# Finer loading of the first modulation units, earlier weight splits at the start, and residual adds shared between the Vector engine and GpSimd at the layer boundaries

A Trainium2 kernel in raw Bass, reviewed for correctness before it was run.

## The reference

~~~python
import math
import jax, jax.numpy as jnp
from jax import lax
import numpy as np
D_MODEL = 1024
BATCH = 1
SEQ = 1024
DEPTH = 2
N_A_LAYERS = DEPTH // 2
N_B_LAYERS = DEPTH - N_A_LAYERS
RET_HEADS = 4
RET_QK_DIM = D_MODEL // RET_HEADS
RET_V_DIM = 2 * D_MODEL // RET_HEADS
RET_CHUNK = 128
ROPE_BASE = 10000.0
SWA_HEADS = 16
SWA_KV_HEADS = 4
SWA_GROUP = SWA_HEADS // SWA_KV_HEADS
SWA_HEAD_DIM = 64
WINDOW = 128
BLOCK = WINDOW
REL_BUCKETS = 32
REL_MAX_DIST = 128
D_FF = 2816
CONV_WIDTH = 3
NORM_EPS = 1e-6
kernel_name = "yoco_retention_swa_sink_hybrid"
def rmsnorm(x, g):
    x32 = x.astype(jnp.float32)
    y = x32 * lax.rsqrt(jnp.mean(x32 * x32, axis=-1, keepdims=True) + NORM_EPS)
    return (y * g.astype(jnp.float32)).astype(x.dtype)
def adaln_in(x, g, shift, scale):
    return rmsnorm(x, g) * (1 + scale[:, None, :]) + shift[:, None, :]
def rotary(x, pos):
    d = x.shape[-1]
    half = d // 2
    inv = ROPE_BASE ** (-jnp.arange(half, dtype=jnp.float32) / half)
    ang = pos.astype(jnp.float32)[:, None] * inv[None, :]
    cos = jnp.cos(ang)[None, :, None, :]
    sin = jnp.sin(ang)[None, :, None, :]
    x32 = x.astype(jnp.float32)
    x1, x2 = x32[..., :half], x32[..., half:]
    return jnp.concatenate([x1 * cos - x2 * sin, x2 * cos + x1 * sin], axis=-1)
def retention(h, w_in, w_out):
    B, S, _ = h.shape
    H, dk, dv, C = RET_HEADS, RET_QK_DIM, RET_V_DIM, RET_CHUNK
    NC = S // C
    proj = h @ w_in
    q, k, v, g = jnp.split(proj, [H * dk, 2 * H * dk, 2 * H * dk + H * dv], axis=-1)
    pos = jnp.arange(S)
    q = rotary(q.reshape(B, S, H, dk), pos)
    k = rotary(k.reshape(B, S, H, dk), pos) * (dk ** -0.5)
    v = v.reshape(B, S, H, dv).astype(jnp.float32)
    def to_chunks(t):
        return t.reshape(B, NC, C, H, t.shape[-1]).transpose(1, 0, 3, 2, 4)
    log_gamma = jnp.log(1.0 - 2.0 ** (-5.0 - jnp.arange(H, dtype=jnp.float32)))
    idx = jnp.arange(C, dtype=jnp.float32)
    diff = idx[:, None] - idx[None, :]
    dmask = jnp.where(diff[None] >= 0, jnp.exp(jnp.maximum(diff, 0.0)[None] * log_gamma[:, None, None]), 0.0)
    xi = jnp.exp((idx[None, :] + 1.0) * log_gamma[:, None])
    zeta = jnp.exp((C - 1.0 - idx[None, :]) * log_gamma[:, None])
    g_chunk = jnp.exp(C * log_gamma)
    def step(R, qkv):
        qc, kc, vc = qkv
        s = jnp.einsum('bhqd,bhkd->bhqk', qc, kc) * dmask[None]
        inner = jnp.einsum('bhqk,bhkv->bhqv', s, vc)
        cross = jnp.einsum('bhqd,bhdv->bhqv', qc, R) * xi[None, :, :, None]
        R_new = R * g_chunk[None, :, None, None] + jnp.einsum('bhkd,bhkv->bhdv', kc, vc * zeta[None, :, :, None])
        return R_new, inner + cross
    R0 = jnp.zeros((B, H, dk, dv), jnp.float32)
    _, o = lax.scan(step, R0, (to_chunks(q), to_chunks(k), to_chunks(v)))
    o = o.transpose(1, 0, 3, 2, 4).reshape(B, S, H, dv)
    mu = jnp.mean(o, axis=-1, keepdims=True)
    var = jnp.mean(jnp.square(o - mu), axis=-1, keepdims=True)
    o = ((o - mu) * lax.rsqrt(var + NORM_EPS)).reshape(B, S, H * dv).astype(h.dtype)
    return (jax.nn.silu(g) * o) @ w_out
def shared_kv(x, g, shift, scale, w_kv):
    B, S, _ = x.shape
    NB = S // BLOCK
    h = adaln_in(x, g, shift, scale)
    k, v = jnp.split(h @ w_kv, 2, axis=-1)
    def band(t):
        t = t.reshape(B, S, SWA_KV_HEADS, SWA_HEAD_DIM)
        t = jnp.pad(t, ((0, 0), (BLOCK, 0), (0, 0), (0, 0)))
        tb = t.reshape(B, NB + 1, BLOCK, SWA_KV_HEADS, SWA_HEAD_DIM)
        return jnp.concatenate([tb[:, :-1], tb[:, 1:]], axis=2)
    return band(k), band(v)
def rel_bias_band(table):
    i = jnp.arange(BLOCK)[:, None]
    j = jnp.arange(2 * BLOCK)[None, :]
    dist = i + BLOCK - j
    n = jnp.maximum(dist, 0)
    max_exact = REL_BUCKETS // 2
    large = max_exact + (jnp.log(jnp.maximum(n, 1).astype(jnp.float32) / max_exact)
                         / math.log(REL_MAX_DIST / max_exact) * (REL_BUCKETS - max_exact)).astype(jnp.int32)
    large = jnp.minimum(large, REL_BUCKETS - 1)
    bucket = jnp.where(n < max_exact, n, large)
    bias = table[bucket].astype(jnp.float32)
    bias = bias.transpose(2, 0, 1).reshape(SWA_KV_HEADS, SWA_GROUP, BLOCK, 2 * BLOCK)
    win = (dist >= 0) & (dist < WINDOW)
    return bias, win
def swa_sink_attention(h, w_q, w_o, sinks, k_band, v_band, bias, mask):
    B, S, _ = h.shape
    NB = S // BLOCK
    q = (h @ w_q).reshape(B, NB, BLOCK, SWA_KV_HEADS, SWA_GROUP, SWA_HEAD_DIM)
    s = jnp.einsum('bnqhgd,bnkhd->bnhgqk', q, k_band).astype(jnp.float32) * (SWA_HEAD_DIM ** -0.5)
    s = s + bias[None, None]
    s = jnp.where(mask[None, :, None, None], s, -jnp.inf)
    sink = sinks.astype(jnp.float32).reshape(SWA_KV_HEADS, SWA_GROUP)[None, None, :, :, None, None]
    m = jnp.maximum(jnp.max(s, axis=-1, keepdims=True), sink)
    e = jnp.exp(s - m)
    p = e / (jnp.sum(e, axis=-1, keepdims=True) + jnp.exp(sink - m))
    o = jnp.einsum('bnhgqk,bnkhd->bnqhgd', p.astype(v_band.dtype), v_band)
    return o.reshape(B, S, SWA_HEADS * SWA_HEAD_DIM) @ w_o
def conv_ffn(h, w_up, conv_w, conv_b, w_down):
    S = h.shape[1]
    u = h @ w_up
    u_pad = jnp.pad(u, ((0, 0), (CONV_WIDTH - 1, 0), (0, 0)))
    uc = conv_b + sum(conv_w[j] * u_pad[:, j:j + S] for j in range(CONV_WIDTH))
    gate, val = jnp.split(uc, 2, axis=-1)
    return (jax.nn.silu(gate) * val) @ w_down
def setup_inputs(seed: int = 0) -> dict:
    key = jax.random.key(seed)
    ks = jax.random.split(key, 24)
    D, F = D_MODEL, D_FF
    nrm = lambda k, shape, s: jax.random.normal(k, shape, jnp.float32) * s
    ret_in_cols = 2 * RET_HEADS * RET_QK_DIM + 2 * RET_HEADS * RET_V_DIM
    return {
        "x": nrm(ks[0], (BATCH, SEQ, D), 1.0),
        "c": nrm(ks[1], (BATCH, D), 1.0),
        "norm_g": 1.0 + nrm(ks[2], (DEPTH, 4, D), 0.05),
        "ada_w": nrm(ks[3], (DEPTH, D, 6 * D), 0.1 * D ** -0.5),
        "ada_b": nrm(ks[4], (DEPTH, 6 * D), 0.01),
        "ret_w_in": nrm(ks[5], (N_A_LAYERS, D, ret_in_cols), D ** -0.5),
        "ret_w_out": nrm(ks[6], (N_A_LAYERS, RET_HEADS * RET_V_DIM, D), (RET_HEADS * RET_V_DIM) ** -0.5),
        "kv_norm_g": 1.0 + nrm(ks[7], (D,), 0.05),
        "kv_ada_w": nrm(ks[8], (D, 2 * D), 0.1 * D ** -0.5),
        "kv_ada_b": nrm(ks[9], (2 * D,), 0.01),
        "kv_w": nrm(ks[10], (D, 2 * SWA_KV_HEADS * SWA_HEAD_DIM), D ** -0.5),
        "swa_w_q": nrm(ks[11], (N_B_LAYERS, D, SWA_HEADS * SWA_HEAD_DIM), D ** -0.5),
        "swa_w_o": nrm(ks[12], (N_B_LAYERS, SWA_HEADS * SWA_HEAD_DIM, D), (SWA_HEADS * SWA_HEAD_DIM) ** -0.5),
        "swa_sinks": nrm(ks[13], (N_B_LAYERS, SWA_HEADS), 0.5),
        "rel_bias": nrm(ks[14], (REL_BUCKETS, SWA_HEADS), 0.5),
        "ffn_w_up": nrm(ks[15], (DEPTH, D, 2 * F), D ** -0.5),
        "ffn_conv_w": nrm(ks[16], (DEPTH, CONV_WIDTH, 2 * F), CONV_WIDTH ** -0.5),
        "ffn_conv_b": nrm(ks[17], (DEPTH, 2 * F), 0.01),
        "ffn_w_down": nrm(ks[18], (DEPTH, F, D), F ** -0.5),
    }
def reference(x, c, norm_g, ada_w, ada_b, ret_w_in, ret_w_out, kv_norm_g, kv_ada_w, kv_ada_b, kv_w,
              swa_w_q, swa_w_o, swa_sinks, rel_bias, ffn_w_up, ffn_conv_w, ffn_conv_b, ffn_w_down):
    S = x.shape[1]
    NB = S // BLOCK
    c_act = jax.nn.silu(c)
    bias, win = rel_bias_band(rel_bias)
    kpos = jnp.arange(NB)[:, None] * BLOCK - BLOCK + jnp.arange(2 * BLOCK)[None, :]
    mask = win[None] & (kpos >= 0)[:, None, :]
    k_band = None
    v_band = None
    for l in range(DEPTH):
        mod = c_act @ ada_w[l] + ada_b[l]
        sh_m, sc_m, gt_m, sh_f, sc_f, gt_f = jnp.split(mod, 6, axis=-1)
        h = adaln_in(x, norm_g[l, 0], sh_m, sc_m)
        if l < N_A_LAYERS:
            y = retention(h, ret_w_in[l], ret_w_out[l])
        else:
            i = l - N_A_LAYERS
            y = swa_sink_attention(h, swa_w_q[i], swa_w_o[i], swa_sinks[i], k_band, v_band, bias, mask)
        x = x + (1 + gt_m)[:, None, :] * rmsnorm(y, norm_g[l, 1])
        h = adaln_in(x, norm_g[l, 2], sh_f, sc_f)
        y = conv_ffn(h, ffn_w_up[l], ffn_conv_w[l], ffn_conv_b[l], ffn_w_down[l])
        x = x + (1 + gt_f)[:, None, :] * rmsnorm(y, norm_g[l, 3])
        if l == N_A_LAYERS - 1:
            kv_mod = c_act @ kv_ada_w + kv_ada_b
            kv_shift, kv_scale = jnp.split(kv_mod, 2, axis=-1)
            k_band, v_band = shared_kv(x, kv_norm_g, kv_shift, kv_scale, kv_w)
    return x
_drawn_inputs = setup_inputs
def setup_inputs(seed=0):
    import zlib
    import numpy as np
    out = dict(_drawn_inputs(seed))
    spreads = {}
    factors = {'swa_sinks': 8.0, 'ffn_conv_b': 4.106}
    for name, (base, spread) in spreads.items():
        noise = np.random.default_rng([zlib.crc32(name.encode()), seed]).standard_normal(out[name].shape)
        drawn = base * np.exp(spread * noise) if base else spread * noise
        out[name] = __import__('jax').numpy.asarray(drawn.astype(out[name].dtype))
    for name, factor in factors.items():
        out[name] = (out[name] * factor).astype(out[name].dtype)
    return out
~~~

## The kernel before

This version passed the check below.

Parts that the change does not touch are left out, as marked.

~~~python
import math
from contextlib import ExitStack
import numpy as np
import concourse.bass as bass
from concourse import mybir
F32 = mybir.dt.float32
F32R = mybir.dt.float32r
ACT = mybir.ActivationFunctionType
ALU = mybir.AluOpType
AX = mybir.AxisListType
P = 128
D = 1024
S = 1024
KT = D // P
TT = S // P
HALF = 512
RH = 4
DK = D // RH
DV = 2 * D // RH
CH = 128
NC = S // CH
QH = 16
KVH = 4
HD = 64
BLK = 128
NB = S // BLK
FF = 2816
FT = FF // P
NG = FT // 2
EPS = 1e-6
NEG = -1e30
NVEC = 14
M_SH_M0, M_SC_M0, M_GT_M0, M_SH_F0, M_SC_F0, M_GT_F0, M_SH_KV, M_SC_KV = range(8)
M_SH_M1, M_SC_M1, M_GT_M1, M_SH_F1, M_SC_F1, M_GT_F1 = range(8, 14)
RET_SLOTS = 16
RET_UPS = 8
RET_ENTRIES = RET_SLOTS + 3 * KT
FFN_SLOTS = 6 * NG
KV_SLOTS = 4
SWA_SLOTS = 4
N_FFN0 = RET_SLOTS * RH
N_KV = N_FFN0 + FFN_SLOTS
N_SWA = N_KV + KV_SLOTS
N_FFN1 = N_SWA + SWA_SLOTS * KVH
N_SLOTS = N_FFN1 + FFN_SLOTS
U_FFN0 = RET_UPS * RH
U_KV = U_FFN0 + 4 * NG
U_SWA = U_KV + KV_SLOTS
U_FFN1 = U_SWA + 2 * KVH
ADA_UNITS = {0: 4, 1: 4, 6: 8, 7: 4, 8: 4}
RET_LOCAL = [j + sum(n for a, n in ADA_UNITS.items() if a < j) for j in range(RET_SLOTS)]
RET_FIRST = 3
D_FFN0 = 8 * RH
D_SWA = D_FFN0 + 2 * NG
D_FFN1 = D_SWA + 2 * KVH
N_FIRST = 2 * KT
E_LATER = (NVEC - 2) * KT
N_ENTRIES = N_SLOTS + E_LATER
C_ADAB = 0
C_NORM = C_ADAB + NVEC * KT
C_KVN = C_NORM + 8 * KT
C_CW = C_KVN + KT
C_CB = C_CW + 2 * 3 * 2 * FT
N_COLS = C_CB + 2 * 2 * FT
T_XI = 0
T_GINV = T_XI + RH * CH
T_ZETA = T_GINV + RH
T_GC = T_ZETA + RH
T_TRI = T_GC + RH
T_ID = T_TRI + CH
T_ONES = T_ID + P
N_TAB = T_ONES + P
BODY_UPS = (0, 1, 2, 3, 6, 7, 8, 9)
ML = 384
def trunk(nc, x_in, c_d, cols_d, first_d, stream_d, sinks_d, rel_d, rope_d, tab_d, hot_d, out):
    x_mid = [nc.dram_tensor(f"x_mid{i}", (S, D), F32).ap() for i in range(3)]
    k_dram = nc.dram_tensor("k_dram", (2 * P, S), F32).ap()
    bias_dram = nc.dram_tensor("bias_dram", (QH, P * ML), F32).ap()
    ctx = ExitStack()
    with ctx:
        offset = [nc.sbuf_base + (-nc.sbuf_base) % 32]
        def put(name, cols, dt=F32, at=None):
            where = offset[0] if at is None else at
            t = nc.alloc_sbuf_tensor_at(name, [P, cols], dt, offset=where)
            if at is None:
                offset[0] += 4 * cols + (-4 * cols) % 32
            return t, where
        h_t, h_at = put("H_hi", KT * S, F32R)
        H_hi = h_t.ap().rearrange("p (k s) -> p k s", k=KT)
        H_lo = put("H_lo", KT * S, F32R)[0].ap().rearrange("p (k s) -> p k s", k=KT)
        first = put("first", N_FIRST * 1024, at=h_at)[0].ap().rearrange("p (e c) -> p e c", e=N_FIRST)
        y_acc = put("y_acc", TT * D)[0].ap().rearrange("p (t d) -> p t d", t=TT)
        g_t, g_at = put("G_hi", 4 * S, F32R)
        G_hi = g_t.ap().rearrange("p (f s) -> p f s", f=4)
        G_lo = put("G_lo", 4 * S, F32R)[0].ap().rearrange("p (f s) -> p f s", f=4)
        qk = put("qk", 4 * S, at=g_at)[0].ap().rearrange("p (f s) -> p f s", f=4)
        turned = put("turned", 2 * 1024, at=g_at + 4 * 2 * S)[0].ap().rearrange("p (r c) -> p r c", r=2)
        raw = put("raw", 2 * 1024)[0].ap().rearrange("p (r c) -> p r c", r=2)
        W_hi = put("W_hi", 2 * 1024, F32R)[0].ap().rearrange("p (r c) -> p r c", r=2)
        W_lo = put("W_lo", 2 * 1024, F32R)[0].ap().rearrange("p (r c) -> p r c", r=2)
        scr = put("scratch", 4 * 1024)[0].ap().rearrange("p (f s) -> p f s", f=4)
        state = put("state", 2 * 1024)[0].ap().rearrange("p (r c) -> p r c", r=2)
        cols = put("cols", N_COLS)[0].ap()
# ... lines 104 to 128 left out
        rel = put("rel", QH)[0].ap()
        hot = put("hot", ML)[0].ap()
        brow = put("brow", ML)[0].ap()
        assert offset[0] <= nc.sbuf_usable_end, offset[0]
        tri = tab[:, T_TRI:T_TRI + CH]
        ident = tab[:, T_ID:T_ID + P]
        ones = tab[:, T_ONES:T_ONES + P]
        pows = small[:, 0:1]
        bn6 = small[:, 8:14]
        mv = small[:, 16:20].rearrange("p (r c) -> p r c", r=2)
        ve = small[:, 20:22]
        rv = small[:, 22:24]
        ps = ctx.enter_context(nc.psum_tensor("ps", [P, 8 * 512], F32))
        def bank(b, n=1):
            return ps[:, 512 * b:512 * (b + n)]
        def sem(name):
            return ctx.enter_context(nc.semaphore(name))
        landed = [sem("landed0"), sem("landed1")]
        first_in = [sem(f"first_in{i}") for i in range(4)]
        first_sum = sem("first_sum")
        used = sem("used")
        w_hi = sem("w_hi")
        slot_done = sem("slot_done")
        u_free = sem("u_free")
        d_ready, d_free = sem("d_ready"), sem("d_free")
        consts, tabs_in, apart = sem("consts"), sem("tabs_in"), sem("apart")
        rope_in = sem("rope_in")
        dve, rd_link, mx_link = sem("dve"), sem("rd_link"), sem("mx_link")
        a_bn, conv_mid = sem("a_bn"), sem("conv_mid")
        ada_out = sem("ada_out")
        y_zero = sem("y_zero")
        x_first = [sem(f"x_first{t}") for t in range(TT)]
        x_in_sem = [sem(f"x_in{i}") for i in range(4)]
        x_out_sem = [sem(f"x_out{i}") for i in range(4)]
        b_diag, b_row, b_gate = sem("b_diag"), sem("b_row"), sem("b_gate")
        b_sq, b_ms, b_rs, b_y, b_x, b_xn = (sem(n) for n in ("b_sq", "b_ms", "b_rs", "b_y", "b_x", "b_xn"))
        t_ready, h_tmp, h_hi, h_lo = sem("t_ready"), sem("h_tmp"), sem("h_hi"), sem("h_lo")
        rot_add, k_rot = sem("rot_add"), sem("k_rot")
        a_kt, a_kv, a_s, a_m = (sem(n) for n in ("a_kt", "a_kv", "a_s", "a_m"))
        a_r, a_R, a_o, a_mv, a_ve, a_rs = (sem(n) for n in ("a_r", "a_R", "a_o", "a_mv", "a_ve", "a_rs"))
        a_on, a_ot, a_oe = (sem(n) for n in ("a_on", "a_ot", "a_oe"))
        g_sg, g_mul, g_hi, g_lo = (sem(n) for n in ("g_sg", "g_mul", "g_hi", "g_lo"))
        c_init = sem("c_init")
        kv_out, kv_vt, kv_vtok = sem("kv_out"), sem("kv_vt"), sem("kv_vtok")
        kd_in, bias_in, vg_in, ns_in = (sem(n) for n in ("kd_in", "bias_in", "vg_in", "ns_in"))
        r_set, r_in, r_mm, r_row, r_out = (sem(n) for n in ("r_set", "r_in", "r_mm", "r_row", "r_out"))
        s_qk, s_add, s_mx, s_ex = (sem(n) for n in ("s_qk", "s_add", "s_mx", "s_ex"))
        s_rd, s_p, s_pt, s_tp = (sem(n) for n in ("s_rd", "s_p", "s_pt", "s_tp"))
        s_pv, s_oh, s_ol = (sem(n) for n in ("s_pv", "s_oh", "s_ol"))
        stream = stream_d.rearrange("e p c -> p e c")
        first_units = first_d.rearrange("e p c -> p e c")
        bias_rows = bass.AP(bias_dram.tensor, P - 1, [[P * ML, QH], [ML - 1, P], [1, 2 * BLK]])
        def column(where, k):
            return cols[:, where + k:where + k + 1]
        def norm_at(layer, i):
            return C_NORM + (layer * 4 + i) * KT
        BOUNDARIES = [
            (None, None, x_in, None, norm_at(0, 0), M_SC_M0, M_SH_M0),
            (norm_at(0, 1), M_GT_M0, x_in, x_mid[0], norm_at(0, 2), M_SC_F0, M_SH_F0),
            (norm_at(0, 3), M_GT_F0, x_mid[0], x_mid[1], C_KVN, M_SC_KV, M_SH_KV),
            (norm_at(1, 1), M_GT_M1, x_mid[1], x_mid[2], norm_at(1, 2), M_SC_F1, M_SH_F1),
            (norm_at(1, 3), M_GT_F1, x_mid[2], out, None, None, None),
        ]
        SQ_BEFORE = [0, TT, 3 * TT, 5 * TT, 7 * TT]
        def squares_done(b, of_x, t):
            if b in (0, 4):
                return SQ_BEFORE[b] + t + 1
            if of_x:
                return SQ_BEFORE[b] + min(2 * t + 4, TT + t + 1)
            return SQ_BEFORE[b] + t + 1 + max(0, t - 2)
        def turn_counts(turn):
            return 2 * KT * turn
        def piece_landed(base, per, i, local):
            r = (base + local) % 2
            return r, 8 * per * i + 16 * ((base + local - r) // 2 + 1)
        LAST_TILES = [(0, 0), (1, 0), (0, 1), (1, 1)] + [(t, half) for t in range(2, TT) for half in range(2)]
        TILES_WITH = [1 + LAST_TILES.index((t, 1)) for t in range(TT)]
        v_tok = scr.rearrange("p r c -> p (r c)").rearrange("p (c v) -> p c v", c=NC)
        head_out = v_tok.rearrange("p c (f s) -> p f c s", f=4)
        modded = state.rearrange("p r (q c) -> p (r q) c", q=2)
        block = ctx.enter_context(nc.Block())
        @block.sync
        def _(sp):
            for t in range(4):
                sp.dma_start(y_acc[:, t, :], x_in[P * t:P * (t + 1), :]).then_inc(x_first[t], 16)
            for i in range(4):
                part = slice(N_FIRST // 4 * i, N_FIRST // 4 * (i + 1))
                sp.dma_start(first[:, part, :], first_units[:, part, :]).then_inc(first_in[i], 16)
            for e in range(2):
                sp.dma_start(raw[:, e, :], stream[:, e, :]).then_inc(landed[e], 16)
            for t in range(4, TT):
                sp.dma_start(y_acc[:, t, :], x_in[P * t:P * (t + 1), :]).then_inc(x_first[t], 16)
            sp.dma_start(rope, rope_d).then_inc(rope_in, 16)
            with sp.Fori(1, N_ENTRIES // 2) as i:
                for r in range(2):
                    sp.wait_ge(used, 2 * i + (r - 1))
                    sp.dma_start(raw[:, r:r + 1, :], stream[:, bass.ds(2 * i + r, 1), :]).then_inc(landed[r], 16)
        @block.tensor
        def _(pe):
            def weights(w, parts):
                return (W_hi[:, w, :].rearrange("p (k f) -> p k f", k=parts),
                        W_lo[:, w, :].rearrange("p (k f) -> p k f", k=parts))
            def up_part(j, half, k):
                wh, wl = weights(j % 2, KT)
                o = bank(2 * (j % 2) + half)
                tok = slice(HALF * half, HALF * (half + 1))
                nc.tensor.matmul(o, wh[:, k, :], H_hi[:, k, tok], start=(k == 0), stop=False)
                nc.tensor.matmul(o, wh[:, k, :], H_lo[:, k, tok], start=False, stop=False)
                return nc.tensor.matmul(o, wl[:, k, :], H_hi[:, k, tok], start=False, stop=(k == KT - 1))
            def up_ready(piece, u):
                pe.wait_ge(used, piece + 1)
# ... lines 240 to 246 left out
            def down_slot(piece, dslot, w, f0, acts_hi=G_hi, acts_lo=G_lo):
                pe.wait_ge(used, piece + 1)
                wh, wl = weights(w, 2)
                for t in range(TT):
                    pe.wait_ge(d_free, TT * dslot + (t + 1))
                    o = bank(4 + t % 2)
                    tok = slice(P * t, P * (t + 1))
                    for f in range(2):
                        nc.tensor.matmul(o, acts_hi[:, f0 + f, tok], wh[:, f, :], start=(f == 0), stop=False)
# ... lines 256 to 258 left out
            def turn(number, i, xn_base):
# ... lines 260 to 264 left out
                for t in range(4):
                    last = nc.tensor.transpose(bank(6 + k % 2)[:, P * t:P * (t + 1)],
                                               y_acc[:, 4 * half + t, P * k:P * (k + 1)], ident)
                last.then_inc(t_ready, 1)
            def first_pair(piece, u, number, b):
# ... lines 270 to 310 left out
            first_pair(0, 0, 0, 0)
            def retention_chunk(h, c, part):
                tok = slice(CH * c, CH * (c + 1))
                if part == "turn":
# ... lines 315 to 526 left out
        def _(act):
            def split(n, piece, w):
                r, value = piece
                act.wait_ge(landed[r], value)
                act.wait_ge(slot_done, n + 1)
                nc.scalar.activation(W_hi[:, w, :], raw[:, r, :], ACT.Copy).then_inc(w_hi, 1)
            def sum_squares(b, of_x, t):
                count = squares_done(b, of_x, t)
                if count > 1:
                    act.wait_ge(b_sq, count - 1)
                src, col = (scr[:, t % 4, :] if b > 0 else y_acc[:, t, :], TT + t) if of_x else (y_acc[:, t, :], t)
                nc.scalar.activation(bank(4 if of_x and t >= 6 else 2, 2), src, ACT.Square,
                                     accum_out=ssq[:, col:col + 1]).then_inc(b_sq, 1)
            def load_x(b, t):
                act.dma_start(scr[:, t % 4, :],
                              BOUNDARIES[b][2][P * t:P * (t + 1), :]).then_inc(x_in_sem[t % 4], 16)
            def load_next(b, old):
                act.wait_ge(x_out_sem[old], 16 * (2 * (b - 1) + 1))
                if BOUNDARIES[b][4] is not None:
                    act.wait_ge(b_xn, TT * b + old + 1)
                load_x(b, old + 4)
            def normalise(b, t):
                act.wait_ge(b_rs, squares_done(b, True, t))
                nc.scalar.activation(y_acc[:, t, :], scr[:, t % 4, :] if b > 0 else y_acc[:, t, :], ACT.Copy,
                                     scale=rs[:, TT + t:TT + t + 1]).then_inc(b_xn, 1)
            def turn_hi(number, units):
# ... lines 553 to 557 left out
            def boundary(b, number, n, piece, d_slots, g_count):
                _, _, _, x_new, norm_g, _, _ = BOUNDARIES[b]
                def next_split(m):
                    split(n + m, piece_landed(piece + m, 0, 0, 0), m % 2)
                if b != 3:
                    next_split(1)
                act.wait_ge(g_lo, g_count)
                for t in range(4):
                    load_x(b, t)
                act.wait_ge(b_row, b)
                nc.scalar.activation(gate_sb[:, 0, :], bank(0, 2), ACT.Copy).then_inc(b_gate, 1)
                for i in range(TT + 2):
                    if i < TT:
                        act.wait_ge(d_free, TT * (d_slots - 2) + 2 + TILES_WITH[i])
                        sum_squares(b, False, i)
                    if i == TT and norm_g is not None:
                        next_split(2)
                        next_split(3)
                    if i >= 2:
                        t = i - 2
                        act.wait_ge(b_x, TT * (b - 1) + t + 1)
                        act.dma_start(x_new[P * t:P * (t + 1), :],
                                      scr[:, t % 4, :]).then_inc(x_out_sem[t % 4], 16)
                        if norm_g is not None:
                            sum_squares(b, True, t)
                            if t > 0:
                                normalise(b, t - 1)
                    if 4 <= i < 8:
                        load_next(b, i - 4)
                    if i == TT and norm_g is not None:
                        turn_hi(number, range(4))
                if norm_g is not None:
                    normalise(b, TT - 1)
                    turn_hi(number, range(4, 2 * KT))
                for i in range(4):
                    act.wait_ge(x_out_sem[i], 16 * 2 * b)
            act.dma_start(cols, cols_d).then_inc(tabs_in, 16)
            act.dma_start(tab, tab_d).then_inc(tabs_in, 16)
            act.dma_start(c_row, c_d.to_broadcast([P, D])).then_inc(tabs_in, 16)
            act.wait_ge(tabs_in, 48)
            nc.scalar.activation(c_row, c_row, ACT.Silu).then_inc(consts, 1)
            for t in range(TT):
                if t == 4:
                    for n in range(2):
                        split(n, piece_landed(n, 0, 0, 0), n)
                act.wait_ge(x_first[t], 16)
                sum_squares(0, True, t)
# ... lines 605 to 607 left out
            turn_hi(0, range(KT, 2 * KT))
            split(2, piece_landed(2, 0, 0, 0), 0)
            def retention_head(h, last):
                n0 = RET_SLOTS * h + 2
                for j in range(12 if last else RET_SLOTS):
                    split(n0 + (j + 1), piece_landed(RET_FIRST, RET_ENTRIES, h, RET_LOCAL[j]), (j + 1) % 2)
                    if j == 6:
                        for c in range(NC + 2):
# ... lines 616 to 637 left out
            def ffn(layer, n0, u0, g0):
                def take(val, f, u, done, fp, buf, scratch_free=None):
# ... lines 640 to 648 left out
                    if val:
                        act.wait_ge(u_free, u + 2)
                        nc.scalar.activation(scr[:, 2 * fp, :], scr[:, 2 * fp, :], ACT.Silu).then_inc(g_sg, 1)
                        act.wait_ge(g_mul, f + (g0 + 1))
                        nc.scalar.activation(G_hi[:, buf, :], scr[:, 2 * fp + 1, :], ACT.Copy).then_inc(g_hi, 1)
                for j in range(1, 4):
                    split(n0 + j + 1, piece_landed(n0 + E_LATER + 1, 0, 0, j), (j + 1) % 2)
# ... lines 656 to 671 left out
            def take_kv(j):
                act.wait_ge(slot_done, N_KV + j + 3)
                nc.scalar.activation(scr[:, j, :], bank(2 * (j % 2), 2), ACT.Copy).then_inc(u_free, 1)
            def split_later(n):
                split(n, piece_landed(n + E_LATER, 0, 0, 0), n % 2)
# ... lines 677 to 680 left out
            for f in range(2):
                act.dma_start(k_dram[P * f:P * (f + 1), :], scr[:, f, :]).then_inc(kv_out, 16)
            act.wait_ge(r_mm, 1)
            nc.scalar.activation(brow[0:QH, :], bank(4)[0:QH, 0:ML], ACT.Copy).then_inc(r_row, 1)
# ... lines 685 to 755 left out
        def _(v):
            links = [0]
            def link(ins):
                links[0] += 1
                ins.then_inc(dve, 1)
                v.wait_ge(dve, links[0])
            def split(n, r, w):
                v.wait_ge(w_hi, n + 1)
                nc.vector.tensor_tensor(W_lo[:, w, :], raw[:, r, :], W_hi[:, w, :].bitcast(F32),
                                        ALU.subtract).then_inc(used, 1)
            def weighted_sum(weights, out):
                return nc.vector.scalar_tensor_tensor(weights, weights, 1.0, c_row, ALU.mult, ALU.mult, accum_out=out)
            def ada_unit(k, piece):
                r, value = piece
                v.wait_ge(landed[r], value)
                weighted_sum(raw[:, r, :], ada_sum[:, k:k + 1]).then_inc(used, 1)
            def ada_column(vec, piece):
                v.wait_ge(used, piece + 1)
                nc.vector.tensor_tensor(mods[:, bass.ds(KT * vec, KT)], ada_sum,
                                        cols[:, bass.ds(KT * vec + C_ADAB, KT)], ALU.add).then_inc(ada_out, 1)
                v.wait_ge(ada_out, vec - 1)
            def gain(dst, scale, g_col):
                return nc.vector.scalar_tensor_tensor(dst, mods[:, KT * scale:KT * (scale + 1)], 1.0,
                                                      cols[:, g_col:g_col + KT], ALU.add, ALU.mult)
            def turn_tmp(number, shift, units):
                for i in units:
# ... lines 782 to 785 left out
                    nc.vector.tensor_scalar(modded[:, i % 4, :], bank(6 + k % 2),
                                            amul[:, k:k + 1], mods[:, KT * shift + k:KT * shift + k + 1],
                                            ALU.mult, ALU.add).then_inc(h_tmp, 1)
            def boundary(b, number, n, dslot):
                norm_y, gate, _, _, norm_g, scale, shift = BOUNDARIES[b]
                if b != 3:
                    split(n + 1, (n + 1) % 2, 1)
                v.wait_ge(ada_out, NVEC - 2)
                if norm_g is not None:
                    link(gain(amul, scale, norm_g))
                link(gain(gvec, gate, norm_y))
                nc.vector.tensor_tensor(gate_sb[:, 1, :].rearrange("p (k f) -> p k f", k=KT),
                                        ident.unsqueeze(1).to_broadcast([P, KT, P]),
                                        gvec.unsqueeze(2).to_broadcast([P, KT, P]), ALU.mult).then_inc(b_diag, 1)
                def add_to_residual(t):
                    v.wait_ge(b_rs, squares_done(b, False, t))
                    nc.vector.scalar_tensor_tensor(y_acc[:, t, :], y_acc[:, t, :], rs[:, t:t + 1],
                                                   gate_sb[:, 0, :], ALU.mult, ALU.mult).then_inc(b_y, 1)
                    v.wait_ge(b_y, TT * (b - 1) + t + 1)
                    v.wait_ge(x_in_sem[t % 4], 16 * (2 * (b - 1) + t // 4 + 1))
                    nc.vector.tensor_tensor(scr[:, t % 4, :], scr[:, t % 4, :], y_acc[:, t, :],
                                            ALU.add).then_inc(b_x, 1)
                done = 0
                for i in range(TT):
                    for idx in range(done, TILES_WITH[i]):
                        t, half = LAST_TILES[idx]
                        if t < TT - 1:
                            v.wait_ge(d_ready, (TT - 1) * dslot + idx + 1)
                        else:
                            v.wait_ge(slot_done, n + half + 3)
                        y = y_acc[:, t, HALF * half:HALF * (half + 1)]
                        nc.vector.tensor_tensor(y, bank(4 + idx % 2), y, ALU.add).then_inc(d_free, 1)
                    done = TILES_WITH[i]
                    if i == 0:
                        v.wait_ge(b_gate, b)
                    else:
                        add_to_residual(i - 1)
                if norm_g is not None:
                    for m in (2, 3):
                        split(n + m, (n + m) % 2, m % 2)
                    turn_tmp(number, shift, range(4))
                add_to_residual(TT - 1)
                if norm_g is not None:
                    turn_tmp(number, shift, range(4, 2 * KT))
            def add_tile(t, half, ready, value):
                v.wait_ge(ready, value)
                y = y_acc[:, t, HALF * half:HALF * (half + 1)]
                nc.vector.tensor_tensor(y, bank(4 + t % 2), y, ALU.add).then_inc(d_free, 1)
            def down_step(n, dslot, half, others, after=range(0, TT, 2), add_tile=add_tile):
                others = list(others)
                for t in range(TT):
                    if t < TT - 1:
                        add_tile(t, half, d_ready, (TT - 1) * dslot + (t + 1))
                    else:
                        add_tile(t, half, slot_done, n + 3)
                    if others and t in after:
                        others.pop(0)()
            v.wait_ge(consts, 1)
            for e in range(N_FIRST):
                if e % 4 == 0:
                    v.wait_ge(first_in[e // 4], 16)
                weighted_sum(first[:, e, :], mods[:, e:e + 1]).then_inc(first_sum, 1)
            for n in range(2):
                split(n, n, n)
            v.wait_ge(first_sum, N_FIRST)
            link(nc.vector.tensor_tensor(mods[:, 0:N_FIRST], mods[:, 0:N_FIRST], cols[:, C_ADAB:C_ADAB + N_FIRST],
                                         ALU.add))
            link(gain(amul, M_SC_M0, norm_at(0, 0)))
            turn_tmp(0, M_SH_M0, range(2 * KT))
            def rotate(n, i, part, which="both"):
                v.wait_ge(slot_done, n + 3)
                x = bank(2 * part, 2)
                sin_to, cos_to = scr[:, 2 * i + part, :], qk[:, 2 * i + part, :]
                if which != "sin":
                    nc.vector.tensor_tensor(cos_to, x, rope[:, 0, :], ALU.mult)
                if which != "cos":
                    nc.vector.tensor_tensor(sin_to, x, rope[:, 1, :], ALU.mult).then_inc(u_free, 1)
            split(2, 0, 0)
            v.wait_ge(rope_in, 16)
            rotate(0, 0, 0)
            def retention_head(h, last):
                n0, vec0 = RET_SLOTS * h + 2, 3 * h + 2
# ... lines 868 to 871 left out
                for j in range(12 if last else RET_SLOTS):
                    def next_split():
                        split(n0 + (j + 1), (RET_FIRST + RET_LOCAL[j]) % 2, (j + 1) % 2)
                    def add_value(t, half, ready, value):
                        v.wait_ge(ready, value)
                        if j == 2 and t == 0:
                            v.wait_ge(rot_add, 4 * h + 3)
                        if j == 2 and t == 4:
                            v.wait_ge(k_rot, h + 1)
                        if j == 2 and t == 6:
                            v.wait_ge(rot_add, 4 * h + 4)
                        tile = v_tok[:, t, :]
                        if j == 2:
                            nc.vector.tensor_copy(tile, bank(4 + t % 2)).then_inc(d_free, 1)
                        else:
                            nc.vector.tensor_tensor(tile, bank(4 + t % 2), tile, ALU.add).then_inc(d_free, 1)
                    def key_sum():
                        v.wait_ge(u_free, RET_UPS * h + 6)
                        nc.vector.tensor_tensor(qk[:, 3, :], qk[:, 3, :], scr[:, 2, :], ALU.add).then_inc(k_rot, 1)
                    if j == 2:
                        down_step(n0 + 2, 8 * h, 0, [lambda: rotate(n0 + 1, 1, 1, "cos"),
# ... lines 893 to 913 left out
                    if j == 6:
# ... lines 915 to 920 left out
                        for c in range(NC):
                            if c < NC - 1:
# ... lines 923 to 927 left out
                                else:
                                    v.wait_ge(a_R, 7 * h + c)
                                    nc.vector.scalar_tensor_tensor(new, state[:, c % 2, :],
                                                                   tab[:, bass.ds(h + T_GC, 1)], bank(0, 2),
                                                                   ALU.mult, ALU.add).then_inc(a_R, 1)
                            v.wait_ge(a_o, 8 * h + (c + 1))
                            nc.vector.bn_stats(bn6, bank(4 + c % 2)).then_inc(a_bn, 1)
# ... lines 935 to 945 left out
            def ffn(layer, n0, u0, d0, zero):
                c0 = 2 * FT * layer
                def conv(val, f, q, fp):
                    dst, src = scr[:, 2 * fp + val, :], bank(2 * val, 2)
                    col = C_CW + layer * 3 * 2 * FT + val * FT
                    def one_back():
                        v.wait_ge(c_init, q + (c0 + 1))
                        nc.vector.scalar_tensor_tensor(dst[:, 1:], src[:, :S - 1],
                                                       cols[:, bass.ds(f + (col + 2 * FT), 1)], dst[:, 1:],
                                                       ALU.mult, ALU.add).then_inc(conv_mid, 1)
                    def two_back():
                        v.wait_ge(conv_mid, q + (c0 + 1))
                        nc.vector.scalar_tensor_tensor(dst[:, 2:], src[:, :S - 2],
                                                       cols[:, bass.ds(f + col, 1)], dst[:, 2:],
                                                       ALU.mult, ALU.add).then_inc(u_free, 1)
                    return [one_back, two_back]
                def run(steps):
# ... lines 963 to 993 left out
            def biased(g, s):
# ... lines 995 to 999 left out
                nc.vector.tensor_tensor(st, bank(2 * (s % 2), 2).rearrange("p (h c) -> p h c", h=4)[:, :, w0:],
                                        bias[:, :, w0:], ALU.add).then_inc(s_add, 1)
            def maxima(g, s):
                r, w0 = s % 4, (0 if s > 0 else BLK)
# ... lines 1004 to 1011 left out
            def denominators(g, s):
                r = s % 4
                v.wait_ge(s_ex, NB * g + (s + 1))
                nc.vector.tensor_tensor(stat[:, r, 5, :], stat[:, r, 2, :], stat[:, r, 3, :],
                                        ALU.add).then_inc(rd_link, 1)
                v.wait_ge(rd_link, NB * g + (s + 1))
                nc.vector.reciprocal(stat[:, r, 5, :], stat[:, r, 5, :]).then_inc(s_rd, 1)
            def first_blocks(g):
# ... lines 1020 to 1022 left out
                return [bias_there, lambda: maxima(g, 0), lambda: biased(g, 1), lambda: maxima(g, 1),
                        lambda: denominators(g, 0)]
            split(N_SWA + 2, 0, 0)
            for step in first_blocks(0):
                step()
            def attention(g, last):
                n0 = SWA_SLOTS * g + (N_SWA + 2)
                for s in range(2, NB + 5):
                    if s >= 5:
                        b = s - 5
                        v.wait_ge(s_oh, NB * g + (b + 1))
                        o = slice(BLK * b, BLK * (b + 1))
                        nc.vector.tensor_tensor(G_lo[:, 0:2, o],
                                                bank(4 + b % 2)[:, 0:256].rearrange("p (f s) -> p f s", f=2),
# ... lines 1037 to 1042 left out
                    if s == 4:
                        split(n0 + 1, 1, 1)
                if not last:
                    split(n0 + 2, 0, 0)
                    split(n0 + 3, 1, 1)
                    down_step(n0 + 2, 2 * g + D_SWA, 0, [])
                    down_step(n0 + 3, 2 * g + (D_SWA + 1), 1, first_blocks(g + 1) + [lambda: split(n0 + 4, 0, 0)],
                              after=range(TT))
            with v.Fori(0, KVH - 1) as g:
# ... lines 1052 to 1054 left out
            ffn(1, N_FFN1, U_FFN1, D_FFN1, 4)
            boundary(4, None, N_SLOTS - 2, D_FFN1 + 2 * NG - 2)
        @block.gpsimd
        def _(gp):
            def root_mean_squares(b, part):
                if b in (0, 4):
                    order = [(b == 0, t) for t in range(TT)]
                else:
                    order = [(of_x, t - 2 * of_x) for t in range(TT + 2) for of_x in (False, True)
                             if 0 <= t - 2 * of_x < TT]
                chosen = {"all": order, "first half": order[:4], "first": order[:-1], "last": order[-1:]}
                for of_x, t in chosen[part] if isinstance(part, str) else [order[part]]:
                    col, count = t + TT * of_x, squares_done(b, of_x, t)
                    gp.wait_ge(b_sq, count)
                    gp.tensor_scalar(ms[:, col:col + 1], ssq[:, col:col + 1], 1.0 / D, EPS,
                                     ALU.mult, ALU.add).then_inc(b_ms, 1)
                    gp.wait_ge(b_ms, count)
                    gp.tensor_tensor(rs[:, col:col + 1], ms[:, col:col + 1], pows, ALU.pow).then_inc(b_rs, 1)
            def turn_lo(number, units, clear=False):
                for i in units:
                    half, k = i // KT, i % KT
                    tok = slice(HALF * half, HALF * (half + 1))
                    gp.wait_ge(h_hi, turn_counts(number) + i + 1)
                    gp.tensor_tensor(H_lo[:, k, tok], modded[:, i % 4, :],
                                     H_hi[:, k, tok].bitcast(F32), ALU.subtract).then_inc(h_lo, 1)
                if clear:
                    gp.memset(y_acc, 0.0).then_inc(y_zero, 1)
            def boundary(b, number, clear=True):
                root_mean_squares(b, "first")
                turn_lo(number, range(4))
                root_mean_squares(b, "last")
                turn_lo(number, range(4, 2 * KT), clear)
            gp.memset(pows, -0.5).then_inc(slot_done, 2)
            gp.memset(small[:, 1:2], 0.0).then_inc(u_free, 2)
            gp.memset(small[:, 2:3], 0.0).then_inc(d_free, 2)
            gp.wait_ge(slot_done, 2)
            root_mean_squares(0, "first half")
# ... lines 1092 to 1095 left out
            with gp.Fori(0, RH) as h:
                u0 = RET_UPS * h
                for i in range(2):
                    gp.wait_ge(u_free, u0 + (2 * i + 4))
                    a, b = qk[:, 2 * i, :], qk[:, 2 * i + 1, :]
                    gp.tensor_tensor(a, a, scr[:, 2 * i + 1, :], ALU.subtract).then_inc(rot_add, 1)
                    if i == 0:
                        gp.tensor_tensor(b, b, scr[:, 2 * i, :], ALU.add).then_inc(rot_add, 1)
                        gp.wait_ge(rot_add, 4 * h + 2)
                        both = qk[:, 0:2, :].rearrange("p i (c s) -> p (i c) s", c=NC)
# ... lines 1106 to 1108 left out
                for c in range(NC):
                    gp.wait_ge(a_mv, 8 * h + (c + 1))
                    gp.sem_inc(apart, 1)
                    gp.tensor_scalar(ve[:, c % 2:c % 2 + 1], mv[:, c % 2, 1:2], EPS, None, ALU.add).then_inc(a_ve, 1)
                    gp.wait_ge(a_ve, 8 * h + (c + 1))
                    gp.tensor_tensor(rv[:, c % 2:c % 2 + 1], ve[:, c % 2:c % 2 + 1], pows, ALU.pow).then_inc(a_rs, 1)
# ... lines 1115 to 1126 left out
            def ffn(layer, u0, g0):
                def tile(f, u, fp, buf):
                    gp.wait_ge(g_sg, f + (FT * layer + 1))
                    gp.wait_ge(u_free, u + 3)
                    m = scr[:, 2 * fp + 1, :]
                    gp.tensor_tensor(m, m, scr[:, 2 * fp, :], ALU.mult).then_inc(g_mul, 1)
                    gp.wait_ge(g_hi, f + (g0 + 1))
                    gp.tensor_tensor(G_lo[:, buf, :], m, G_hi[:, buf, :].bitcast(F32),
# ... lines 1135 to 1240 left out
def kernel(**inputs):
# ... lines 1242 to 1251 left out
    args = [nc.dram_tensor(f"in_{name}", value.shape, mybir.dt.from_np(value.dtype), kind="ExternalInput").ap()
            for name, value in arrays.items()]
    out = nc.dram_tensor("out", (S, D), F32, kind="ExternalOutput").ap()
# ... lines 1255 to 1258 left out
~~~

## The change

The start-up is reordered so the Vector engine waits less. The sixteen first modulation units arrive in seven loads, with the last four units sent singly, and the first two weight pieces are fetched and split halfway through the weighted sums. At each layer boundary GpSimd takes the residual add of token tiles 0, 2 and 4, while the Vector engine keeps the gated scaling of every tile and the adds of the other five. The Vector engine also waits for the gate row only just before its first use.

~~~diff
--- before.py
+++ after.py
@@ -53,8 +53,9 @@
 D_FFN0 = 8 * RH
 D_SWA = D_FFN0 + 2 * NG
 D_FFN1 = D_SWA + 2 * KVH
 N_FIRST = 2 * KT
+FIRST_LOADS = (0, 4, 8, 12, 13, 14, 15)
 E_LATER = (NVEC - 2) * KT
 N_ENTRIES = N_SLOTS + E_LATER
 C_ADAB = 0
 C_NORM = C_ADAB + NVEC * KT
@@ -143,9 +144,9 @@
             return ps[:, 512 * b:512 * (b + n)]
         def sem(name):
             return ctx.enter_context(nc.semaphore(name))
         landed = [sem("landed0"), sem("landed1")]
-        first_in = [sem(f"first_in{i}") for i in range(4)]
+        first_in = [sem(f"first_in{i}") for i in range(len(FIRST_LOADS))]
         first_sum = sem("first_sum")
         used = sem("used")
         w_hi = sem("w_hi")
         slot_done = sem("slot_done")
@@ -161,8 +162,9 @@
         x_in_sem = [sem(f"x_in{i}") for i in range(4)]
         x_out_sem = [sem(f"x_out{i}") for i in range(4)]
         b_diag, b_row, b_gate = sem("b_diag"), sem("b_row"), sem("b_gate")
         b_sq, b_ms, b_rs, b_y, b_x, b_xn = (sem(n) for n in ("b_sq", "b_ms", "b_rs", "b_y", "b_x", "b_xn"))
+        b_x_gp = sem("b_x_gp")
         t_ready, h_tmp, h_hi, h_lo = sem("t_ready"), sem("h_tmp"), sem("h_hi"), sem("h_lo")
         rot_add, k_rot = sem("rot_add"), sem("k_rot")
         a_kt, a_kv, a_s, a_m = (sem(n) for n in ("a_kt", "a_kv", "a_s", "a_m"))
         a_r, a_R, a_o, a_mv, a_ve, a_rs = (sem(n) for n in ("a_r", "a_R", "a_o", "a_mv", "a_ve", "a_rs"))
@@ -200,8 +202,12 @@
             return 2 * KT * turn
         def piece_landed(base, per, i, local):
             r = (base + local) % 2
             return r, 8 * per * i + 16 * ((base + local - r) // 2 + 1)
+        GP_TILES = (0, 2, 4)
+        def residual_done(b, t):
+            ours = GP_TILES if t in GP_TILES else [i for i in range(TT) if i not in GP_TILES]
+            return (b_x_gp if t in GP_TILES else b_x), len(ours) * (b - 1) + list(ours).index(t) + 1
         LAST_TILES = [(0, 0), (1, 0), (0, 1), (1, 1)] + [(t, half) for t in range(2, TT) for half in range(2)]
         TILES_WITH = [1 + LAST_TILES.index((t, 1)) for t in range(TT)]
         v_tok = scr.rearrange("p r c -> p (r c)").rearrange("p (c v) -> p c v", c=NC)
         head_out = v_tok.rearrange("p c (f s) -> p f c s", f=4)
@@ -210,13 +216,14 @@
         @block.sync
         def _(sp):
             for t in range(4):
                 sp.dma_start(y_acc[:, t, :], x_in[P * t:P * (t + 1), :]).then_inc(x_first[t], 16)
-            for i in range(4):
-                part = slice(N_FIRST // 4 * i, N_FIRST // 4 * (i + 1))
+            for i, e in enumerate(FIRST_LOADS):
+                part = slice(e, (FIRST_LOADS + (N_FIRST,))[i + 1])
                 sp.dma_start(first[:, part, :], first_units[:, part, :]).then_inc(first_in[i], 16)
-            for e in range(2):
-                sp.dma_start(raw[:, e, :], stream[:, e, :]).then_inc(landed[e], 16)
+                if i == 1:
+                    for r in range(2):
+                        sp.dma_start(raw[:, r, :], stream[:, r, :]).then_inc(landed[r], 16)
             for t in range(4, TT):
                 sp.dma_start(y_acc[:, t, :], x_in[P * t:P * (t + 1), :]).then_inc(x_first[t], 16)
             sp.dma_start(rope, rope_d).then_inc(rope_in, 16)
             with sp.Fori(1, N_ENTRIES // 2) as i:
@@ -574,9 +581,9 @@
                         next_split(2)
                         next_split(3)
                     if i >= 2:
                         t = i - 2
-                        act.wait_ge(b_x, TT * (b - 1) + t + 1)
+                        act.wait_ge(*residual_done(b, t))
                         act.dma_start(x_new[P * t:P * (t + 1), :],
                                       scr[:, t % 4, :]).then_inc(x_out_sem[t % 4], 16)
                         if norm_g is not None:
                             sum_squares(b, True, t)
@@ -800,12 +807,13 @@
                 def add_to_residual(t):
                     v.wait_ge(b_rs, squares_done(b, False, t))
                     nc.vector.scalar_tensor_tensor(y_acc[:, t, :], y_acc[:, t, :], rs[:, t:t + 1],
                                                    gate_sb[:, 0, :], ALU.mult, ALU.mult).then_inc(b_y, 1)
-                    v.wait_ge(b_y, TT * (b - 1) + t + 1)
-                    v.wait_ge(x_in_sem[t % 4], 16 * (2 * (b - 1) + t // 4 + 1))
-                    nc.vector.tensor_tensor(scr[:, t % 4, :], scr[:, t % 4, :], y_acc[:, t, :],
-                                            ALU.add).then_inc(b_x, 1)
+                    if t not in GP_TILES:
+                        v.wait_ge(b_y, TT * (b - 1) + t + 1)
+                        v.wait_ge(x_in_sem[t % 4], 16 * (2 * (b - 1) + t // 4 + 1))
+                        nc.vector.tensor_tensor(scr[:, t % 4, :], scr[:, t % 4, :], y_acc[:, t, :],
+                                                ALU.add).then_inc(b_x, 1)
                 done = 0
                 for i in range(TT):
                     for idx in range(done, TILES_WITH[i]):
                         t, half = LAST_TILES[idx]
@@ -816,11 +824,12 @@
                         y = y_acc[:, t, HALF * half:HALF * (half + 1)]
                         nc.vector.tensor_tensor(y, bank(4 + idx % 2), y, ALU.add).then_inc(d_free, 1)
                     done = TILES_WITH[i]
                     if i == 0:
+                        continue
+                    if i == 1:
                         v.wait_ge(b_gate, b)
-                    else:
-                        add_to_residual(i - 1)
+                    add_to_residual(i - 1)
                 if norm_g is not None:
                     for m in (2, 3):
                         split(n + m, (n + m) % 2, m % 2)
                     turn_tmp(number, shift, range(4))
@@ -841,13 +850,14 @@
                     if others and t in after:
                         others.pop(0)()
             v.wait_ge(consts, 1)
             for e in range(N_FIRST):
-                if e % 4 == 0:
-                    v.wait_ge(first_in[e // 4], 16)
+                if e in FIRST_LOADS:
+                    v.wait_ge(first_in[FIRST_LOADS.index(e)], 16)
+                if e == KT:
+                    for n in range(2):
+                        split(n, n, n)
                 weighted_sum(first[:, e, :], mods[:, e:e + 1]).then_inc(first_sum, 1)
-            for n in range(2):
-                split(n, n, n)
             v.wait_ge(first_sum, N_FIRST)
             link(nc.vector.tensor_tensor(mods[:, 0:N_FIRST], mods[:, 0:N_FIRST], cols[:, C_ADAB:C_ADAB + N_FIRST],
                                          ALU.add))
             link(gain(amul, M_SC_M0, norm_at(0, 0)))
@@ -1069,8 +1079,14 @@
                     gp.tensor_scalar(ms[:, col:col + 1], ssq[:, col:col + 1], 1.0 / D, EPS,
                                      ALU.mult, ALU.add).then_inc(b_ms, 1)
                     gp.wait_ge(b_ms, count)
                     gp.tensor_tensor(rs[:, col:col + 1], ms[:, col:col + 1], pows, ALU.pow).then_inc(b_rs, 1)
+                    if b > 0 and not of_x and t - 1 in GP_TILES:
+                        t -= 1
+                        gp.wait_ge(b_y, TT * (b - 1) + t + 1)
+                        gp.wait_ge(x_in_sem[t % 4], 16 * (2 * (b - 1) + t // 4 + 1))
+                        gp.tensor_tensor(scr[:, t % 4, :], scr[:, t % 4, :], y_acc[:, t, :],
+                                         ALU.add).then_inc(b_x_gp, 1)
             def turn_lo(number, units, clear=False):
                 for i in units:
                     half, k = i // KT, i % KT
                     tok = slice(HALF * half, HALF * (half + 1))
~~~

## The check

The check is the build for the chip, then a run in the instruction-level simulator with its race detector on. The run must end, and the outputs must be finite and agree with the reference within bounds. The ways it can end:

A. it passes
B. a data race: two accesses to the same memory (SBUF, PSUM or DRAM) that nothing orders, a PSUM bank conflict among them
C. a semaphore race: a wait that different increments can meet, or an increment or clear that is not ordered with a wait and can change what the wait sees
D. deadlock or hang: instructions wait on each other for ever, whether the build finds the cycle, the simulator stops, or the run times out
E. NaN or inf turns up in an output or on the way
F. wrong values: finite, but they differ from the reference by more than the check allows
G. a read of memory that was never written or still holds another tile's data, or an access out of bounds
H. the build refuses the kernel: no space, an operand or instruction that the hardware rules do not allow, or a check of the builder such as low-precision accumulation
I. the chip stops the program with an error

## The review, before the run

**Residual adds (most risk).**
- Tile t in `GP_TILES` is scaled in place by the Vector engine (`.then_inc(b_y, 1)`), then added into `scr[:, t % 4, :]` by GpSimd.
- GpSimd waits `b_y >= TT*(b-1)+t+1` for the scaled tile and `x_in_sem[t % 4]` for the loaded x tile. Both inputs are therefore ordered.
- ACT waits `residual_done(b, t)` before the store, the square and the normalise. Its later overwrite of `y_acc[:, t, :]` thus follows GpSimd's read.

**Counts.**
- GpSimd gives three `b_x_gp` increments per boundary, for tiles 0, 2, 4. ACT waits for 3(b-1)+1, +2, +3.
- The Vector engine gives five `b_x` increments, for tiles 1, 3, 5, 6, 7. ACT waits for 5(b-1)+1 to +5, in that order.
- `b_y` still gets eight per boundary from one in-order engine.
- No other wait on `b_x` appears in the shown code.

**Slot reuse in `scr`.**
- Slot 0 holds tile 0, then tile 4. The second load needs `x_out_sem[0]`, which follows ACT's `b_x_gp` wait, so it follows GpSimd's add.
- Slot 2 goes from GpSimd (tile 2) to the Vector engine (tile 6). The chain is add, `b_x_gp`, store, `x_out_sem`, load, `x_in_sem`, Vector wait.
- No `x_in_sem` wait can be met by a later load, because that load is issued only after the wait has passed.
- Leftover `scr` contents from the FFN are guarded by `act.wait_ge(g_lo, g_count)`, as before.

**Deadlock, b = 1 to 3.** GpSimd's order is F0, F1, add0, F2, X0, F3, add2, X1, F4, X2, F5, add4, X3 and so on (F is a y tile, X an x tile).
- - add0 needs the scaling of tile 0, which needs `b_rs` 1.
- F3 needs ACT's step 3, which needs tile 0 stored; add0 is already past.
- add2 needs the scaling of tile 2, which needs `b_rs` 3, given by F2.
- The Vector scaling of tile 3 needs `b_rs` 5 from F3, which precedes add2.
- The scaling of tile 4 needs `b_rs` 7 from F4. F4 needs X1, which needs the Vector add of tile 1, long done.
- add4 also needs x tile 4, loaded at ACT step 4 once tile 0 is stored and normalised.

No cycle appears. With b = 4 the order is F0 to F7 with the same adds and no X squares, so the chain is shorter. The parts "first" and "last" together issue each add once, since F1, F3 and F5 all lie in `order[:-1]`.

**Gate wait.** `continue` comes after `done = TILES_WITH[i]`, so no tile is repeated. The only Vector work moved ahead of the wait is tile index 3, which reads bank 5. The gate uses banks 0 and 1. The first read of `gate_sb[:, 0, :]` still follows `v.wait_ge(b_gate, b)`.

**PSUM.** X squares 6 and 7 write banks 4 and 5. Tiles 6 and 7 stay on the Vector engine, whose last bank reads precede its add of tile 6, so ACT's `b_x` wait still covers them. GpSimd touches SBUF only, as the Trainium skill's PSUM page requires.

**Start-up.**
- The slices are 0–4, 4–8, 8–12 and then four single units, with seven semaphores. The waits fall at exactly e = 0, 4, 8, 12, 13, 14, 15.
- At e = 8 the Vector engine waits `w_hi`. ACT supplies it after x tiles 0–3 and the two raw loads, none of which depends on the Vector engine.
- `used` rises earlier, so the sync loop may refill `raw` earlier. Each refill still follows the split that read the slot, and that split followed ACT's read.
- `first` lies over `H_hi` and `H_lo`. ACT's writes there need `h_tmp`, which still comes after `v.wait_ge(first_sum, N_FIRST)`.

**Build and numerics.** Semaphores rise by four to about 100, against the 256 on the core, of which some are reserved. The DMA shapes are of a form already in use. The adds are the same fp32 sums.

**Least trust.** The GpSimd add inside `root_mean_squares` deserves the least, because it puts new waits into a stream that the other engines depend on. Unshown waits on `b_x` are the remaining doubt.

Chances: A 92%, B 2%, C 1.5%, D 2.5%, E 0.3%, F 0.7%, G 0.3%, H 0.5%, I 0.2%.
Forecast: A.

## The result

The version passed the check.

## Which parts matter

Each of these was run through the same check:

- the change without its part at lines 804 to 822 (from `v.wait_ge(b_y, TT * (b - 1) + t + 1)`) of the kernel before: failed with a data race ("RaceCondition: Single-core race (core 0) / READ(scratch_60) without proper synchronization with prior op WRITE(scratch_60) which is Pool instruction #158, but this READ is only synchronized with Pool instructions through #155. / Prior Instruction I-10785 :  PL TensorTensor wait:S[x_in0]>=16 out=[dt.float32@scratch_60_set:[[4096, 128], [1, 1024]]] in=[dt.float32@scratch_60_set:[[4096, 128], [1, 1024]], dt.float32@y_acc_52_set:[[8192, 128], [1, 1024]]] op=AluOpType.add  update:S[b_x_gp]++1")
- the change without its part at lines 845 to 1073 (from `if e % 4 == 0:`) of the kernel before: failed with a data race ("RaceCondition: Single-core race (core 0) / READ(first_51) without proper synchronization with prior op WRITE(first_51) that updates first_in4 to 16, but this READ only waited on first_in4 >= 0. The prior op is SDMA packets on HWDGE queue of SP (qSPDynamicHW) engines 0,1,2,3,4,5,6,7,8,9,10,11,12,13,14,15 (#10 on engine 0). / Prior Instruction I-99 :  SP DMACopy out=[dt.float32@first_51_set+13312:[[16384, 128], [1, 1024]]] in=[dt.float32@in_first_set+1703936:[[1024, 128], [1, 1024]]] queue=qSPDynamicHW mode=Copy oob_is_err=True cce_op=AluOpType.bypass sing")

## Why

The version holds because every tile that changed engine kept a complete chain of waits, and the counts were rebuilt to match.

**Residual adds, boundary 1, tile 0.** The Vector engine scales `y_acc[:, 0, :]` and raises `b_y` to 1. ACT's `load_x` raises `x_in_sem[0]` to 16. GpSimd waits for both, adds into `scr[:, 0, :]` and raises `b_x_gp` to 1. ACT's `act.wait_ge(*residual_done(b, t))` then holds back the store, the square and the normalise.

**One owner per tile.** The Vector engine's add is skipped by `if t not in GP_TILES:`. The run without the part at lines 804 to 822 put all eight Vector adds back while GpSimd kept its three, and it failed with a race on `scratch_60`.

The numbers fit the Vector add of tile 0 as the unnamed reader. GpSimd issues the two steps of the first y square, the two steps of the second, then the add. If the add is Pool #158, the first `ALU.pow` is #155. That is as far as `v.wait_ge(b_rs, squares_done(b, False, t))` reaches for tile 0. Had the race been ordered, the scaled y tile would also have been added to x twice (not run).

**Counts.** At each boundary `b_x_gp` rises by 3 and `b_x` by 5. ACT's targets start from 3(b-1) and 5(b-1). Keeping the old target `TT * (b - 1) + t + 1` on `b_x` would, at boundary 1, have let tile 1's add release the store of tile 0 (not run).

**Place in GpSimd's stream.** The add of tile t follows the y root of tile t+1. For tile 0 at boundaries 1 to 3 the order is F0, F1, add, F2, X0, F3, where F is a y root and X an x root. X0 needs ACT's square, which stands behind ACT's `b_x_gp` wait, so the add must come before X0. Had it come after F3, GpSimd would wait at X0 for ACT while ACT waited for an add later in GpSimd's own code. That is a deadlock (not run).

**Slot reuse.** Tile 4 is loaded into slot 0 only after `x_out_sem[0]`, which follows tile 0's add and store. The later owner, on either engine, waits for `x_in_sem`.

**First loads.** Units 12 to 15 arrive singly, and the Vector engine waits at `if e in FIRST_LOADS:`. The run without the part at lines 845 to 1073 waited only at e = 0, 4, 8, 12, on `first_in[0]` to `first_in[3]`. Its race names `first_in4` and offset 13312, counted in elements, which is 13 × 1024: unit 13, loaded but not waited for. That run also removed GpSimd's adds, which would have left ACT waiting on `b_x_gp` for ever; it failed before that could show.

**Earlier splits.** At e = 8 the Vector engine waits for `w_hi`. ACT's copy needs `landed`, `slot_done` (raised to 2 by GpSimd's memset) and its first squares, none of which waits for the Vector engine beyond that point.

**Later gate wait.** Only one tile add, index 3 in bank 5, moves ahead of `v.wait_ge(b_gate, b)`. The first use of the gate row still follows the wait.

**Not settled.** No run isolates the gate move, the earlier splits, the earlier `raw` loads or the choice of tiles 0, 2 and 4. Neither left-out run removed just one idea. No timing is shown.

## On a chip

The simulator pass gives a result and an ordering, not a speed. By the Trainium skill's SBUF page, a Vector instruction with two SBUF inputs and a GpSimd instruction that reads SBUF block each other on the shared port pair, so the new adds may stall the Vector engine or be stalled by it on a chip; this concerns time rather than values, and no chip run is shown.

## The review in hindsight

The forecast of A was right. The deciding step was to write out GpSimd's order ("F0, F1, add0, F2, X0, F3, add2, …") and set it beside ACT's steps and the Vector scaling. That showed each add standing before the x root that depends on it.

The count of three `b_x_gp` and five `b_x` increments per boundary against `residual_done` closed the other likely failure, a wait met by the wrong tile. The check that the seven waits fall "at exactly e = 0, 4, 8, 12, 13, 14, 15" is the very property whose loss the second left-out run reports as a race on `first_in4`.

The doubt about unshown waits on `b_x` was fair, and the pass removes it as far as this check reaches. One small gap is that the `w_hi` argument did not mention ACT's `slot_done` wait, which GpSimd's first memset satisfies. It does not alter the conclusion.

## What to carry to other kernels

When work on a shared buffer moves from one engine to another, check at least three things together: the old engine no longer does it, the new engine waits for every input, and each consumer waits on the new engine's semaphore with a recounted target. The run that left the old adds in place failed with a race.

When a load is cut into more pieces, match every piece's semaphore with a wait before its first read. A wait on an earlier piece did not cover unit 13 here, and the Trainium skill's DMA page says that being on one queue does not make an earlier DMA's data land before a later one's.
